# A change to a kernel

A Trainium2 kernel in Tile. Each change is traced through the code before it is run; then its result is given, and at the end why.

## The inputs

From the reference program:

~~~python
D_MODEL = 1024
BATCH = 1
SEQ = 512
DEPTH = 1
HEAD_DIM_A = 64
WIDTH_A = D_MODEL // 2
N_HEADS_A = WIDTH_A // HEAD_DIM_A
HEAD_DIM_B = 64
WIDTH_B = D_MODEL // 2
N_HEADS_B = WIDTH_B // HEAD_DIM_B
CONV_K = 5
CHUNK = 64
N_DIR = 2
N_GROUPS = 4
EXPERTS_PER_GROUP = 8
N_EXPERTS = N_GROUPS * EXPERTS_PER_GROUP
TOP_K = 2
D_EXPERT = D_MODEL // 4
N_MOD = 6
EPS = 1e-6
NEG_INF = -1e30
SPLIT_WIDTHS = (3 * WIDTH_A, WIDTH_A, 2 * N_DIR * N_HEADS_A,
                2 * WIDTH_B, WIDTH_B, WIDTH_B, 2 * N_DIR * N_HEADS_B, 2 * D_MODEL)
D_IN = sum(SPLIT_WIDTHS)
SPLIT_POINTS = tuple(sum(SPLIT_WIDTHS[: i + 1]) for i in range(len(SPLIT_WIDTHS) - 1))
kernel_name = "hybrid_gdn_mlstm_hiermoe_adaln"
~~~

The reference program's inputs, by name, type and shape:

~~~text
x: float32 [1, 512, 1024]
c: float32 [1, 1024]
ada_w: float32 [1, 1024, 6144]
ada_b: float32 [1, 6144]
norm_mix_g: float32 [1, 1024]
norm_ffn_g: float32 [1, 1024]
w_in: float32 [1, 1024, 6208]
gdn_conv_w: float32 [1, 5, 1536]
gdn_a_log: float32 [1, 2, 8]
gdn_dt_bias: float32 [1, 2, 8]
gdn_norm_g: float32 [1, 64]
mlstm_conv_w: float32 [1, 5, 1024]
mlstm_i_bias: float32 [1, 2, 8]
mlstm_f_bias: float32 [1, 2, 8]
mlstm_norm_g: float32 [1, 512]
w_branch_a: float32 [1, 512, 1024]
w_branch_b: float32 [1, 512, 1024]
w_out: float32 [1, 1024, 1024]
router_group: float32 [1, 1024, 4]
router_expert: float32 [1, 1024, 32]
w_gate: float32 [1, 32, 1024, 256]
w_up: float32 [1, 32, 1024, 256]
w_down: float32 [1, 32, 256, 1024]
final_norm_g: float32 [1024]
~~~

## The kernel

This version passes the check below. Parts that the changes do not touch are left out, as marked.

~~~python
from contextlib import ExitStack
from itertools import chain, islice
import concourse.bass as bass
import concourse.tile as tile
from concourse import mybir
F32 = mybir.dt.float32
F32R = mybir.dt.float32r
I32 = mybir.dt.int32
AF = mybir.ActivationFunctionType
OP = mybir.AluOpType
AX = mybir.AxisListType
PSUM = bass.MemoryType.PSUM
D, S, H, HD = 1024, 512, 8, 64
KD = D // 128
NT = S // 128
NCH = S // 64
NE, FE = 32, 256
EPS = 1e-6
NEG = -1e30
KEPT = ["ident", "blk64", "negf", "negb", "mskf", "mskb", "off32", "half32"]
GATE = ["anti", "tri64f", "tri64b", "tri128f", "tri128b", "sel0", "sel1", "last", "first"]
# ... lines 22 to 32 stand in the diff
    "bwh40": "v", "bwl00": "v", "bwl02": "v", "bwl03": "v", "bwl40": "v", "bwl41": "v", "ca0_0": "v", "ca0_3": "v",
    "ca1_0": "v", "ca1_2": "v", "ca1_3": "v", "cab0_1": "v", "cab0_3": "v", "cab1_0": "v", "cav2": "v", "cb3": "v",
    "cd0_0": "p", "cdb0_1": "p", "cdb0_3": "p", "cdv1": "p", "cdv2": "p", "cdv3": "p", "cxb0_3": "v", "cxb1_1": "v",
    "cxv1": "v", "cxv3": "v", "di01": "v", "di03": "a", "di12": "a", "di20": "a", "dn01": "g", "dn20": "g",
    "dn31": "g", "er00": "v", "er01": "v", "full0": "v", "full3": "g", "full4": "v", "full6": "v", "full7": "v",
# ... lines 38 to 59 left out
def make_consts():
# ... lines 61 to 64 left out
    m = {
# ... lines 66 to 75 left out
        "first": (i == 0) & (j >= 0),
# ... lines 77 to 83 left out
        "ones": np.ones((128, 128)),
        "slots": (j < 4) & (i // 32 == j) | (j == 4) * (i % 32) | (j == 5) * i,
    }
    return np.concatenate([np.asarray(m[k], np.float32) for k in CONSTS], axis=1)
def bcast_rows(ap_tensor, offset, n, parts=128):
    return bass.AP(tensor=ap_tensor, offset=offset, ap=[[0, parts], [1, n]])
# ... lines 90 to 94 left out
def _body(tc, nc, ctx, ins, out, consts_in):
    V, A, G, PE, DMA = nc.vector, nc.scalar, nc.gpsimd, nc.tensor, nc.sync
    x, w_in, ada_w = ins["x"][0], ins["w_in"][0], ins["ada_w"][0]
    pc = ctx.enter_context(tc.tile_pool(name="consts", bufs=1, side="left"))
# ... lines 99 to 101 left out
    psum = {"pool": stP.enter_context(tc.tile_pool(name="psum", bufs=1, space=PSUM)),
            "tags": {tag: (512, int(n)) for tag, n in zip(("acc", "m", "c"), eng("psum", "233", ["233", "242", "224", "323", "332"]))}}
    pdr = ctx.enter_context(tc.tile_pool(name="dram", bufs=1, space=bass.MemoryType.DRAM))
    uid = [0]
    def ps(tag, shape=None):
        uid[0] += 1
        n, b = psum["tags"][tag]
        return psum["pool"].tile([128, n], F32, name=f"ps_{tag}{uid[0]}", tag=tag, bufs=b)
    def dram(name, shape, dt=F32):
        return pdr.tile(shape, dt, name=name)
    ENGINE = {"v": V, "g": G}
    def nb(key, default, *choices):
        return eng("#" + key, default, (default,) + choices)
    def move(key, dst, src, scale=None, default="a", choices="av"):
        e = eng(key, default, choices)
        if e == "a":
            A.activation(dst, src, AF.Copy, **({} if scale is None else {"scale": scale}))
        elif scale is None:
            ENGINE[e].tensor_copy(dst, src)
        else:
            ENGINE[e].tensor_scalar(dst, src, scale, None, op0=OP.mult)
    def both(key, dst, a, b, op, default="v", choices="vg"):
        ENGINE[eng(key, default, choices)].tensor_tensor(dst, a, b, op=op)
    stS = ctx.enter_context(ExitStack())
    sm = stS.enter_context(tc.tile_pool(name="small", bufs=1, side="right"))
    rows = sm.tile([64, 128], F32, name="rows")
    DMA.dma_start(rows[56:64], ins["c"].rearrange("a (k p) -> (a k) p", p=128))
    DMA.dma_start(rows[0:48], ins["ada_b"].rearrange("a (k p) -> (a k) p", p=128))
    DMA.dma_start(rows[48:56], ins["norm_mix_g"].rearrange("a (k p) -> (a k) p", p=128))
    ident = pc.tile([128, 128], F32, name="ident")
    DMA.dma_start(ident, consts_in[:, 0:128])
    cst = sm.tile([128, len(KEPT) - 1, 128], F32, name="cst")
    C = {k: cst[:, i, :] for i, k in enumerate(KEPT[1:])}
    C["ident"] = ident
    def more_consts(pool, names):
        t = pool.tile([128, len(names), 128], F32, name="cst" + names[0])
        i0 = CONSTS.index(names[0])
        C.update({k: t[:, i, :] for i, k in enumerate(names)})
        return lambda: DMA.dma_start(t.rearrange("p a b -> p (a b)"), consts_in[:, i0 * 128:(i0 + len(names)) * 128])
    ones = pc.tile([128, 2], F32, name="ones2")
    V.memset(ones, 1.0)
    half = pc.tile([128, 16], F32, name="half")
    V.memset(half, -0.5)
    def rsqrt_small(dst, src, n):
        return G.tensor_tensor(dst, src, half[:src.shape[0], :n], op=OP.pow)
    cols = sm.tile([128, 64], F32, name="cols")
    pt = ps("m")
    PE.transpose(pt[:, :64], rows, C["ident"][:64, :64])
    V.tensor_copy(cols, pt[:, :64])
    cT = sm.tile([128, 8], F32, name="cT")
    th8 = sm.tile([128, 8], F32, name="th8")
# ... lines 153 to 158 stand in the diff
    hn_hi = ppr.tile([128, KD, S], F32R, name="hn_hi")
    hn_lo = ppr.tile([128, KD, S], F32R, name="hn_lo")
    cv = pr.enter_context(tc.tile_pool(name="conv", bufs=1, side="right"))
    stE = ctx.enter_context(ExitStack())
    load_gate_consts = more_consts(stE.enter_context(tc.tile_pool(name="gconst", bufs=1, side="right")), GATE)
    st1 = ctx.enter_context(ExitStack())
    s1 = st1.enter_context(tc.tile_pool(name="gtmp", bufs=1, side="right"))
# ... lines 166 to 168 left out
    p0 = st0.enter_context(tc.tile_pool(name="start", bufs=1, side="left"))
    xt = p0.tile([128, NT, D], F32, name="xt")
# ... lines 171 to 173 left out
    def load_w(src, n, name, first=False):
        raw = ppr.tile([128, KD, 128], F32, name=name + "_raw", tag="wraw", bufs=RAWP)
        for (s, o, m) in src:
            DMA.dma_start(raw[:, :, o:o + m], s.rearrange("(k p) n -> p k n", p=128))
        if not first:
            hi = ppr.tile([128, KD, 128], F32R, name=name + "_hi", tag="whi", bufs=nb("whi", 2, 3))
            lo = ppr.tile([128, KD, 128], F32R, name=name + "_lo", tag="wlo", bufs=nb("wlo", 2, 3))
        else:
            hi, lo = (pf.tile([128, KD, 128], F32R, name=f"{name}_{i}") for i in range(2))
        move("hi" + name, hi[:, :, :n], raw[:, :, :n], choices="avg")
        both("lo" + name, lo[:, :, :n], raw[:, :, :n], hi[:, :, :n].bitcast(F32), OP.subtract, "g")
# ... lines 185 to 193 left out
    adaw = {}
    def ada_load(q):
        adaw[q] = p0.tile([128, KD, 2, 256], F32, name=f"adaw{q}", tag="adaw", bufs=3)
        for b in range(2):
            c0 = b * D + q * 256
            DMA.dma_start(adaw[q][:, :, b], ada_w[:, c0:c0 + 256].rearrange("(k p) n -> p k n", p=128))
    times = {}
    def start(n):
        for ch in START[n]:
# ... lines 203 to 209 left out
    xnT = p0.tile([128, KD, S], F32, name="xnT")
    ss = p0.tile([128, NT], F32, name="ss")
    rst = p0.tile([128, NT], F32, name="rst")
    for t in range(NT):
        A.activation(xnT[:, 0:2].rearrange("p k s -> p (k s)"), xt[:, t], AF.Square, accum_out=ss[:, t:t + 1])
        V.tensor_scalar(ss[:, t:t + 1], ss[:, t:t + 1], 1.0 / D, EPS, op0=OP.mult, op1=OP.add)
        rsqrt_small(rst[:, t:t + 1], ss[:, t:t + 1], 1)
        move(f"xt{t}", xt[:, t], xt[:, t], rst[:, t:t + 1], choices="avg")
    for k in range(KD):
# ... lines 219 to 222 left out
    ab = sm.tile([128, 2, KD], F32, name="ab")
    ep = [ps(tag) for tag in [tag for tag in ("acc", "c", "m") for _ in range(psum["tags"][tag][1])][:5]]
    def early_part(i, q):
        (hi, lo), n = early[i]
        o = ep[i][:n]
        for k in (2 * q, 2 * q + 1):
            PE.matmul(o, hi[:, k, :n], hn_hi[:, k], start=(k == 0), stop=False)
            PE.matmul(o, hi[:, k, :n], hn_lo[:, k], start=False, stop=False)
            PE.matmul(o, lo[:, k, :n], hn_hi[:, k], start=False, stop=(k == KD - 1))
    in_order = ctx.enter_context(ExitStack())
# ... lines 233 to 248 stand in the diff
        V.scalar_tensor_tensor(ab[:, 1, k0:k0 + 2], ab[:, 1, k0:k0 + 2], 1.0,
                               cols[:, 48 + k0:50 + k0], op0=OP.add, op1=OP.mult)
        for k in (k0, k0 + 1):
            full = cv.tile([128, S], F32, name=f"full{k}", tag="cx", bufs=nb("cx", 2, 3))
            if eng(f"full{k}", "a", "avg") == "a":
                A.activation(full, xnT[:, k], AF.Identity, scale=ab[:, 1, k:k + 1], bias=ab[:, 0, k:k + 1])
# ... lines 255 to 258 left out
            both(f"hn{k}", hn_lo[:, k], full, hn_hi[:, k].bitcast(F32), OP.subtract, "v" if q == 3 else "g")
# ... lines 260 to 262 left out
    for nm, n in (("gdn_conv_w", 12), ("mlstm_conv_w", 8)):
        w = p0.tile([128, KD, 2, 256], F32, name="cwr" + nm, tag="adaw", bufs=3).rearrange("p k b n -> p (k b n)")
        DMA.dma_start(w[:5, 0:n * 128], ins[nm][0])
# ... lines 266 to 274 left out
    def proj_tile(c0):
# ... lines 276 to 279 left out
        p = ps("acc")
        for k in range(KD):
            PE.matmul(p, hi[:, k], hn_hi[:, k], start=(k == 0), stop=False)
            PE.matmul(p, hi[:, k], hn_lo[:, k], start=False, stop=False)
            PE.matmul(p, lo[:, k], hn_hi[:, k], start=False, stop=(k == KD - 1))
# ... lines 285 to 287 left out
    A.activation(gT, p[:64], AF.Copy)
# ... lines 289 to 294 left out
    for i, nm in enumerate(("gdn_dt_bias", "mlstm_f_bias", "mlstm_i_bias", "gdn_a_log")):
        a = ins[nm]
        DMA.dma_start(bias[:, i], bass.AP(tensor=a.tensor, offset=a.offset, ap=[[0, 128], [1, 16]]))
# ... lines 298 to 301 left out
    def bb(i, d):
        return bias[:, i, d * 8:d * 8 + 8].unsqueeze(1).to_broadcast([128, NT, H])
    for d in range(2):
# ... lines 305 to 307 left out
        A.activation(bet[:, d], gv[:, :, 0, d, 1], AF.Tanh, scale=0.5)
    V.tensor_scalar(zz[:, 1], zz[:, 1], -1.0, None, op0=OP.mult)
    V.tensor_scalar(bet, bet, 0.5, 0.5, op0=OP.mult, op1=OP.add)
# ... lines 311 to 313 left out
    A.activation(az, az, AF.Exp, scale=-1.0)
    ea = s1.tile([128, 16], F32, name="ea")
    A.activation(ea, bias[:, 3], AF.Exp)
    A.activation(az, az, AF.Ln, bias=1.0)
    V.scalar_tensor_tensor(zf, zf, 0.0, az, op0=OP.max, op1=OP.add)
    V.tensor_scalar(ea, ea, -1.0, None, op0=OP.mult)
    V.tensor_tensor(zz[:, 0], zz[:, 0], ea.rearrange("p (d h) -> p d h", d=2).unsqueeze(2).to_broadcast([128, 2, NT, H]),
# ... lines 321 to 327 left out
    for d, (t64, t128) in enumerate((("tri64f", "tri128f"), ("tri64b", "tri128b"))):
# ... lines 329 to 336 left out
    for c in range(2):
        p = ps("m")
        PE.matmul(p[:, :192], C[f"sel{c}"], y1.rearrange("p q d t h -> p (q d t h)"), start=True, stop=True)
        pv = p[:, :192].rearrange("p (qd t hp hh) -> p qd t hp hh", qd=6, t=NT, hp=4)
        for hh in range(2):
            pr_ = slice(hh * 64, hh * 64 + 64)
            dst = pk.rearrange("p q d hp (t c) -> p (q d) t hp c", c=2)
# ... lines 344 to 355 left out
    tmp = s1.tile([128, NT, 2, 16], F32, name="yrow")
# ... lines 357 to 383 left out
    def mlstm_scalars():
        st1 = ctx.enter_context(ExitStack())
        s1 = st1.enter_context(tc.tile_pool(name="mtmp", bufs=1, side="left"))
        apd = s1.tile([128, 2, NT, 40], F32, name="apd")
        G.memset(apd, 0.0)
        aa = sm.tile([128, 2, NT, H], F32, name="aa")
        V.tensor_tensor(aa, ii, yb, op=OP.subtract)
# ... lines 391 to 419 left out
        pv = p[:, :480].rearrange("p (k t c) -> p k t c", k=3, t=NT)
# ... lines 421 to 455 left out
        for _ in range(n):
# ... lines 457 to 463 left out
        A.activation(th, p, AF.Tanh, scale=0.5)
# ... lines 465 to 487 left out
        A.activation(th, ac, AF.Tanh, scale=0.5)
        sh = (lambda a: a.rearrange("p (n c) -> p n c", n=NCH)) if len(dst.shape) == 3 else (lambda a: a)
        V.scalar_tensor_tensor(dst, sh(th), 1.0, sh(ac), op0=OP.add, op1=OP.mult)
# ... lines 491 to 520 left out
    def gdn_pair(hp):
# ... lines 522 to 527 left out
        for j, col0 in ((0, 512), (1, 0)):
            p = proj_tile(col0 + hp * 128)
            nm = f"{j}_{hp}"
# ... lines 531 to 542 left out
        A.activation(nrm, nrm, AF.Exp, scale=-0.5)
# ... lines 544 to 575 left out
    def gdn_value(hp):
        p = proj_tile(1024 + hp * 128)
        nm = f"v{hp}"
# ... lines 579 to 584 left out
    for o in ORDER_A:
        if o == "x":
            mrow, aa, emt, ew, spb = mlstm_scalars()
# ... lines 588 to 592 left out
        for _ in g_:
# ... lines 594 to 642 left out
    pmd = stM.enter_context(tc.tile_pool(name="modw", bufs=1, side="right"))
# ... lines 644 to 649 left out
    def mod_chunk(q):
# ... lines 651 to 655 left out
        if way == "v":
            acc = pmd.tile([128, 256], F32, name=f"ac{q}", tag="ac", bufs=nb("ac", 1, 2))
# ... lines 658 to 671 left out
        if way != "v":
# ... lines 673 to 675 left out
            acc = wt[0][:, 0]
# ... lines 677 to 691 left out
    pb = stB.enter_context(tc.tile_pool(name="mlstm", bufs=1, side="right"))
# ... lines 693 to 695 left out
    def mlstm_pair(hp):
# ... lines 697 to 706 left out
        to = pb.tile([128, S], F32, name=f"to{hp}", tag="to", bufs=nb("to", 1, 2))
        A.activation(to, p, AF.Tanh, scale=0.5)
# ... lines 709 to 740 left out
        tot = pb.tile([128, 2, 2, NT, 65], F32, name=f"tot{hp}", tag="tot", bufs=nb("tot", 1, 2))
# ... lines 742 to 819 left out
        V.scalar_tensor_tensor(to, to, 1.0, p, op0=OP.add, op1=OP.mult)
# ... lines 821 to 829 left out
    def prep():
# ... lines 831 to 854 left out
        off = C["off32"][:, 0:64]
# ... lines 856 to 897 left out
    def scan():
        px_ = stC.enter_context(tc.tile_pool(name="scan", bufs=1, side="left"))
        z = None
        for s in range(NCH):
# ... lines 902 to 907 left out
            def rows(hh):
# ... lines 909 to 927 left out
            if s < NCH - 1:
                p = ps("c")
                pu = p.rearrange("p (d a j) -> p d a j", d=2, a=4)
# ... lines 931 to 983 left out
            p = ps("acc")
# ... lines 985 to 993 left out
    def first_branch():
        for hp in range(4):
# ... lines 996 to 1003 left out
            V.tensor_reduce(r, s2, axis=AX.X, op=OP.add)
            V.tensor_scalar(r, r, 1.0 / 64, EPS, op0=OP.mult, op1=OP.add)
            rsqrt_small(r, r, NCH)
            both(f"on{hp}", o, o, r.unsqueeze(2).to_broadcast([128, NCH, 64]), OP.mult)
            zv = zg.rearrange("p (n c) -> p n c", c=64)
            def gated(hh, n, m, res):
                z = zv[halves[hh], n:n + m]
                V.tensor_tensor(z, z, res, op=OP.mult)
            exchange(lambda n, both: oa[:, hp, n:min(n + 2, NCH)].rearrange("p n c -> p (n c)") if both
                     else oa[halves[1], hp, n], gated)
# ... lines 1014 to 1020 left out
    def operands():
        while stored and not unprojected[0]:
            i = stored.pop(0)
# ... lines 1024 to 1027 left out
    def second_branch():
        def merge(j, p):
# ... lines 1030 to 1033 left out
            both(f"yl{j}", yT[1][:, j], mg, yT[0][:, j].bitcast(F32), OP.subtract)
# ... lines 1035 to 1040 left out
    for c, n in (("p", 5), ("s", 8), ("g", 20), ("m", 28), ("d", 16)):
        for _ in range(n - ORDER_B.count(c) - ORDER_C.count(c) - (ORDER_A.count(c) if c == "g" else 0)):
# ... lines 1043 to 1046 left out
    hh = [pE.tile([128, 2, D], F32, name=f"h1{j}", tag="h1", bufs=2) for j in range(2)]
    h1 = [hh[t // 2][:, t % 2] for t in range(NT)]
    low = ctx.enter_context(tc.tile_pool(name="low", bufs=1, side="left"))
    LOW = {"la": 2}
    LOWQ = ("la", "la", "lb", "lc")
    stY = ctx.enter_context(ExitStack())
    pya = stY.enter_context(tc.tile_pool(name="yacc", bufs=1, side="left"))
    yacc = [h1[j // 2][:, j % 2 * S:j % 2 * S + S] for j in range(KD)]
# ... lines 1055 to 1060 left out
    for c in "mgfd":
        while take(todo[c], 1):
            pass
# ... lines 1064 to 1068 left out
    yT = [pY.tile([128, KD, S], F32R, name=f"yT{i}") for i in range(2)]
    modb = pY.tile([128, D], F32, name="modb")
    DMA.dma_start(modb, bass.AP(tensor=mdr.tensor, offset=mdr.offset + 2 * D, ap=[[0, 128], [1, D]]))
    pO = stY.enter_context(tc.tile_pool(name="outw", bufs=1, side="left"))
    def load_out():
        raws = []
        for q in range(4):
            raw = low.tile([128, 2, 512], F32, name=f"wor{q}", tag=LOWQ[q], bufs=LOW.get(LOWQ[q], 1))
            DMA.dma_start(raw, ins["w_out"][0][q * 256:q * 256 + 256, 0:512]
                          .rearrange("(k p) n -> p k n", p=128))
            raws.append(raw)
        return raws
    def out_weights(raws):
        w = []
        for q, raw in enumerate(raws):
# ... lines 1084 to 1086 left out
            both(f"wol{q}", lo, raw, hi.bitcast(F32), OP.subtract, "g")
            w.append((hi, lo))
        return w
    for _ in chain(operands(), second_branch()):
        pass
    wo = [out_weights(load_out())]
    for t in range(NT):
# ... lines 1094 to 1100 stand in the diff
    stW = ctx.enter_context(ExitStack())
    pw = stW.enter_context(tc.tile_pool(name="expw", bufs=1, side="right"))
    RAW = 9
    EXTRA = 4
    def weight_tile(nm):
        return pw.tile([128, 2048], F32, name="wr" + nm, tag="wraw", bufs=RAW)
    def load_part(r, e, c):
        if c == 2:
            DMA.dma_start(r.rearrange("p (e k n) -> p e k n", e=1, k=2), ins["w_down"][0, e].rearrange("e (k p) n -> p e k n", p=128))
        else:
            for b, nm in enumerate(("w_gate", "w_up")):
                DMA.dma_start(r[:, b * 1024:b * 1024 + 1024], ins[nm][0, e]
                              .rearrange("e (p k) n -> p (e k n)", p=128)[:, c * 1024:c * 1024 + 1024])
    WTS = {}
    h1d = dram("h1d", [S, D])
    order = []
# ... lines 1117 to 1122 stand in the diff
            return weight_tile(nm)
        pool, tag, n = ((pwx, "wx", EXTRA) if j < RAW + EXTRA else (pE, "h1", 2) if j < PLACES - 1 else (pw3, "w3", 1))
        return pool.tile([128, 2048], F32, name="wr" + nm, tag=tag, bufs=n)
    def load_ahead(limit):
        while len(WTS) < min(limit, len(order)):
# ... lines 1128 to 1134 stand in the diff
    G.iota(iot, pattern=[[1, 256]], base=0, channel_multiplier=0, allow_small_or_imprecise_dtypes=True)
    slots = kept([128, 8], "slots")
    zero = kept([128, 32], "zero")
    V.memset(zero, 0.0)
    acol = kept([128, 2, KD], "acol")
    DMA.dma_start(acol, mdr[0:2].rearrange("i (p k) -> p i k", p=128))
    ss = kept([128, NT], "ss2")
    e12 = kept([128, NT, 2, 4, 8], "e12")
# ... lines 1143 to 1148 stand in the diff
    pgr = kept([128, NT], "pgr")
    wv = kept([128, 2, NT], "wv")
    off = kept([128, NT + 1, 32], "off")
    V.memset(off[:, 0], 0.0)
    cslot, oslot = (kept([128, 32], nm) for nm in ("cslot", "oslot"))
# ... lines 1154 to 1157 left out
    rw = prl.tile([128, KD, 36], F32, name="rw")
# ... lines 1159 to 1172 left out
    mcol = prl.tile([128, 2, KD], F32, name="mcol")
    V.tensor_copy(mcol.rearrange("p i k -> p (i k)"), p[:, :16])
    rws = prl.tile([128, KD, 36], F32, name="rws")
    V.tensor_tensor(rws, rw, mcol[:, 1].unsqueeze(2).to_broadcast([128, KD, 36]), op=OP.mult)
    rwt = prl.tile([128, 36], F32, name="rwt")
    V.tensor_reduce(rwt, rws.rearrange("p k n -> p n k"), axis=AX.X, op=OP.add)
    V.tensor_tensor(rw, rw, mcol[:, 0].unsqueeze(2).to_broadcast([128, KD, 36]), op=OP.mult)
    p = ps("m")
    PE.matmul(p[:, :36], C["ones"], rwt, start=True, stop=True)
# ... lines 1182 to 1187 left out
    V.tensor_scalar(rev, iot[:, 0:32], -1.0, 64.0, op0=OP.mult, op1=OP.add)
    V.tensor_scalar(modb, modb, 0.5, None, op0=OP.mult)
    pcnt = ps("m")
    trir, onesr = (prt.tile([128, 128], F32R, name=nm) for nm in ("trir", "onesr"))
    A.activation(trir, C["tri128s1"], AF.Copy)
    A.activation(onesr, C["ones"], AF.Copy)
# ... lines 1194 to 1206 left out
    def norm_scale(t):
        sc = ss[:, t:t + 1]
        V.tensor_scalar(sc, s2[:, 1, t:t + 1], s2[:, 0, t:t + 1], 1.0 / D, op0=OP.add, op1=OP.mult)
        rsqrt_small(sc, sc, 1)
    def split_x(t, pool, tags, bufs):
        xv = h1[t].rearrange("q (p k) -> q k p", k=KD)
        hi, lo = (pool.tile([128, 1024], F32R, name=f"x{i}_{t}", tag=tags[i], bufs=bufs[i])
                  .rearrange("q (k p) -> q k p", k=KD) for i in range(2))
        if t < 2:
            full = prl.tile([128, 1024], F32, name=f"xf{t}").rearrange("q (k p) -> q k p", k=KD) if t == 0 else xf[0]
            xf.append(full)
            A.activation(full, xv, AF.Copy, scale=ss[:, t:t + 1])
            A.activation(hi, full, AF.Copy)
            G.tensor_tensor(lo, full, hi.bitcast(F32), op=OP.subtract)
        else:
            A.activation(hi, xv, AF.Copy, scale=ss[:, t:t + 1])
            yield
            V.scalar_tensor_tensor(lo, xv, ss[:, t:t + 1], hi.bitcast(F32), op0=OP.mult, op1=OP.subtract)
        xs[t] = hi, lo
        yield
    def choose(t):
        def small(shape, name, dt=F32):
            return prt.tile(shape, dt, name=f"{name}_{t}", tag=name, bufs=2)
# ... lines 1230 to 1235 left out
        gq, gi, q, at = small([128, 4], "gq"), small([128, 1], "gi"), small([128, 32], "q"), small([128, 1], "at")
        V.tensor_reduce(gmx[:, t:t + 1], gl, axis=AX.X, op=OP.max)
        yield
        V.scalar_tensor_tensor(gq, gl, gmx[:, t:t + 1], rev[:, 0:4], op0=OP.is_ge, op1=OP.mult)
        yield
        V.tensor_reduce(gi, gq, axis=AX.X, op=OP.max)
# ... lines 1242 to 1271 left out
        for _ in main:
# ... lines 1273 to 1275 left out
        for _ in others:
            pass
    def rank(t, es):
# ... lines 1279 to 1288 left out
        V.tensor_reduce(rowf, row, axis=AX.X, op=OP.add)
# ... lines 1290 to 1296 left out
    def project(c, t, part, p):
        ts = slice(t * 128, t * 128 + 128)
        for k in part:
# ... lines 1300 to 1302 left out
            PE.matmul(p, yT[1][:, k, ts], hi[:, k % 2], start=False, stop=(k == KD - 1))
    def residual(c, t, p, E, lead=0):
        for _ in range(lead):
            yield
        cs_ = slice(c * 512, c * 512 + 512)
# ... lines 1308 to 1314 left out
    in_order.enter_context(tc.manual_schedule(engines={mybir.EngineType.PE, mybir.EngineType.Activation,
                                                       mybir.EngineType.DVE, mybir.EngineType.Pool}))
    hT, es, ohs, xs, parts, xf = {}, {}, {}, {}, {}, []
    def out_split(q):
# ... lines 1319 to 1321 left out
        both(f"ol{q}", lo, raw, hi.bitcast(F32), OP.subtract, "g" if q == 1 else "v")
        wo[1].append((hi, lo))
    wo.append([])
    for i in range(2 * NT):
        (c, t), (c1, t1) = divmod(i, NT), divmod(i - 1, NT)
        p = ps("acc")
# ... lines 1328 to 1335 left out
        if c and t >= 2:
            rank(t - 2, es[t - 2])
# ... lines 1338 to 1341 left out
        if c1 == 0 and i >= 1:
            V.tensor_scalar(s2[:, 0, t1:t1 + 1], s2[:, 0, t1:t1 + 1], D * EPS, None, op0=OP.add)
            V.tensor_copy(lg[:, t1], pl[:, t1 * 36:t1 * 36 + 36])
        res = residual(c, t, p, ENGINE[eng(f"res{c}{t}", "v" if t == NT - 1 else "g", "vg")])
        if c and t >= 1:
            others = [res]
            if t >= 2:
                cx = columns(t - 2), split_x(t - 2, low, ("la", ("lb", "lc")[t - 2]), (2, 1))
                others += cx
            if t == NT - 1:
                last2 = choose(t - 1)
                for _ in range(3):
                    next(last2)
# ... lines 1355 to 1363 left out
    xall = pm.tile([128, KD, 2 * S + SEG], F32, name="xall")
    banks = [0]
    def bank(t, k2):
        p = ps(("c", "c", "acc", "c", "acc")[banks[0] % 5])
# ... lines 1368 to 1372 left out
    def dispatch(t, engines, ready=(), part=range(4)):
        for k2, engine in zip(part, engines):
            p = ready[k2] if k2 in ready else bank(t, k2)
            for k in range(2):
# ... lines 1377 to 1380 left out
                else:
                    A.activation(xo, po, AF.Identity, scale=acol[:, 0, kk:kk + 1], bias=acol[:, 1, kk:kk + 1])
                yield
    pwx = stX.enter_context(tc.tile_pool(name="expw2", bufs=1, side="left"))
    load_ahead(RAW + EXTRA)
    ready = {}
    pwd = None
    def route_dispatch():
        for t in range(NT):
# ... lines 1390 to 1396 stand in the diff
            yield
    def route_columns():
        for t in range(2, NT):
            yield from columns(t)
    def route_ranks():
        for t in range(2, NT):
            rank(t, es[t])
            yield
    def route_counts():
        pv = pcnt[:, 0:384].rearrange("p (t e) -> p t e", t=NT)
        V.tensor_copy(cnt, pv[:, :, 32:64])
        yield
        V.scalar_tensor_tensor(base, cnt, -1.0, pv[:, :, 64:96], op0=OP.mult, op1=OP.add)
        yield
# ... lines 1411 to 1416 stand in the diff
        V.tensor_tensor(ge, lg[:, :, 0:4], gmx.unsqueeze(2).to_broadcast([128, NT, 4]), op=OP.subtract)
        yield
    def route_zero():
        G.memset(xall[:, :, 2 * S:], 0.0)
        yield
    def route_scale():
        norm_scale(NT - 1)
        yield
    def route_logits_in():
        nonlocal pwd
        hT[1, NT - 1] = logits_in(NT - 1, 1)
        stT.close()
        pwd = stX.enter_context(tc.tile_pool(name="expd", bufs=1, side="left"))
        yield
# ... lines 1431 to 1437 stand in the diff
        next(steps[ch], None)
    run(*steps.values())
    stR.close()
    stP.close()
    psum["pool"] = ctx.enter_context(tc.tile_pool(name="psum2", bufs=1, space=PSUM))
# ... lines 1443 to 1445 left out
    px = stX.enter_context(tc.tile_pool(name="expx", bufs=1, side="left"))
    gt2 = px.tile([128, 768], F32, name="gt2")
    for i, (n, w) in enumerate(((64, 512), (64, 512), (32, 256), (32, 256), (32, 256), (32, 256))):
        r, c, o = ((i, 0, i * 512) if i < 2 else (i - 2, 512, (i - 2) * 256))
        DMA.dma_start(gt2[r * n:r * n + n, c:c + w], bass.AP(tensor=mdr.tensor, offset=mdr.offset + 3 * D + o, ap=[[0, n], [1, w]]))
    ybuf = dram("ybuf", [2 * S, D])
# ... lines 1452 to 1458 stand in the diff
        vs = nc.values_load_multi_w_load_instructions(
            cols, engines=[mybir.EngineType.Activation], min_val=0, max_val=2 * S,
            skip_runtime_bounds_check_because=skip)[1]
        for t in range(NT):
            o = slice(t * SEG, t * SEG + SEG)
            if len(vs) > NT:
# ... lines 1465 to 1472 stand in the diff
                if n == 64:
                    for b in range(2):
                        PE.matmul(p[64 * b:64 * b + 64, 0:256], xg[:, kk, 0:64], r[:, b], **f)
# ... lines 1476 to 1511 stand in the diff
                                    in_=y, in_offset=None, bounds_check=parts * 2 * S - 1, oob_is_err=False).ins
    def t32(nm, n=32):
        return px.tile([128, n], F32, name=nm)
    jcol, pcol = slots[:, 4:5], slots[:, 5:6]
# ... lines 1516 to 1532 stand in the diff
            for j in range(2, parts):
# ... lines 1534 to 1543 stand in the diff
            V.tensor_tensor(big, src, slots[:, 0:NT].unsqueeze(2).to_broadcast([128, NT, 32]), op=OP.mult)
            yield
            V.tensor_reduce(dst, big.rearrange("p t e -> p e t"), axis=AX.X, op=OP.add)
            yield
        V.tensor_tensor(big, local, base, op=OP.subtract)
        yield
        V.tensor_tensor(big, big, off[:, 0:NT], op=OP.add)
        yield
        V.tensor_tensor(big, big, first.unsqueeze(1).to_broadcast([128, NT, 32]), op=OP.add)
# ... lines 1553 to 1557 left out
        rowf = tmp[:, 0:NT * 2]
        V.tensor_reduce(rowf, e2.rearrange("p t i e -> p (t i) e"), axis=AX.X, op=OP.add)
# ... lines 1560 to 1564 left out
        V.tensor_reduce(pgr, ge, axis=AX.X, op=OP.add)
        yield
        V.tensor_tensor(e21, m12[:, :, 1], m12[:, :, 0], op=OP.subtract)
# ... lines 1568 to 1578 left out
        V.tensor_tensor(wv[:, 1], wv[:, 0], e21, op=OP.mult)
        yield
        V.tensor_reduce(most, cnt.rearrange("p t e -> p e t"), axis=AX.X, op=OP.max)
        yield
        V.tensor_scalar(bstart, most, float(SEG), None, op0=OP.is_gt)
# ... lines 1584 to 1589 stand in the diff
            V.scalar_tensor_tensor(bend, most, float(SEG * b), bend, op0=OP.is_gt, op1=OP.add)
            yield
        V.tensor_tensor(bstart, bstart, bend, op=OP.mult)
        yield
        V.tensor_tensor_scan(bend, bstart, zero, 0.0, op0=OP.add, op1=OP.add)
        yield
        V.tensor_tensor(bstart, bend, bstart, op=OP.subtract)
        yield
# ... lines 1598 to 1614 stand in the diff
        if 0 <= l < NE - 2:
# ... lines 1616 to 1637 stand in the diff
    DMA.dma_start(fg, bass.AP(tensor=ins["final_norm_g"].tensor, offset=ins["final_norm_g"].offset, ap=[[0, 128], [1, D]]))
    rr = [pw.tile([128, 2048], F32, name=f"rr{t}", tag="wraw", bufs=RAW).rearrange("p (i d) -> p i d", i=2) for t in range(NT)]
    hb = [pw.tile([128, 2048], F32, name=f"hb{j}", tag="wraw", bufs=RAW).rearrange("p (t d) -> p t d", t=2) for j in range(2)]
    for j in range(2):
        DMA.dma_start(hb[j], h1d[j * 256:j * 256 + 256].rearrange("(t p) d -> p t d", p=128))
    nblk = nc.values_load(nvi[0:1, 0:1], min_val=0, max_val=NV, skip_runtime_bounds_check_because=skip)
    with tc.For_i(0, nblk, 1) as i:
        num = t32("num", 1)
        V.tensor_copy(num, iot[:, bass.ds(i, 1)])
        one = most
        V.tensor_scalar(one, bend, num, None, op0=OP.is_le)
        ef = t32("ef", 1)
        V.tensor_reduce(ef, one, axis=AX.X, op=OP.add)
        ei = px.tile([128, 1], I32, name="ei")
        V.tensor_scalar(ei, ef, float(NE - 1), None, op0=OP.min)
        V.tensor_scalar(one, iot[:, 0:32], ef, None, op0=OP.is_equal)
        def of_expert(nm, table):
            v = t32(nm, 1)
            V.tensor_tensor(tmp, one, table, op=OP.mult)
            V.tensor_reduce(v, tmp, axis=AX.X, op=OP.add)
            return v
        b0 = of_expert("b0", bstart)
        V.tensor_tensor(b0, num, b0, op=OP.subtract)
        V.tensor_scalar(b0, b0, float(SEG), None, op0=OP.mult)
        jj = t32("jj", 1)
        V.tensor_tensor(jj, jcol, b0, op=OP.add)
        V.tensor_tensor(big, base, one.unsqueeze(1).to_broadcast([128, NT, 32]), op=OP.mult)
        c0 = t32("c0", NT)
        V.tensor_reduce(c0, big, axis=AX.X, op=OP.add)
        V.scalar_tensor_tensor(c0, iot[:, 0:NT], 256.0, c0, op0=OP.mult, op1=OP.add)
        ci = px.tile([128, NT], I32, name="ci")
        V.tensor_scalar(ci, c0, b0, 2.0 * S, op0=OP.add, op1=OP.min)
        ix = px.tile([128, 1], I32, name="ixv")
        far = of_expert("far", cslot)
        V.tensor_scalar(far, far, jj, 4096.0, op0=OP.is_le, op1=OP.mult)
        for nm, table in (("r0", oslot), ("r1", first)):
            V.tensor_tensor(far, far, of_expert(nm, table), op=OP.add)
        V.tensor_tensor(ix, far, jj, op=OP.add)
        ev = nc.values_load(ei[0:1, 0:1], engines=[mybir.EngineType.SP], min_val=0, max_val=NE - 1,
                            skip_runtime_bounds_check_because=skip)
        raw = [weight_tile(f"v_{c}") for c in range(3)]
        for c in range(3):
            load_part(raw[c], bass.ds(ev, 1), c)
        gtv = pwx.tile([128, 2048], F32, name="gtv", tag="wx", bufs=EXTRA)[:, 0:D]
        DMA.dma_start(gtv, bass.AP(tensor=mdr.tensor, offset=mdr.offset + 3 * D, ap=[[0, 128], [1, D]]))
        x_in = low.tile([128, KD, NT * SEG], F32, name="xgv", tag="lc", bufs=1)
        expert_in(ci[0:1], x_in)
        pu = ps("m")
        for kk in range(KD):
            r = raw[kk // 4].rearrange("p (b k n) -> p b k n", b=2, k=4)[:, :, kk % 4]
            PE.matmul(pu.rearrange("q (b n) -> q b n", b=2), x_in[:, kk], r, start=(kk == 0), stop=(kk == KD - 1))
        act = low.tile([128, KD, NT * SEG], F32, name="actv", tag="lb", bufs=1).rearrange("p k n -> p (k n)")[:, 0:FE]
        A.activation(act, pu[:, 0:FE], AF.Tanh, scale=0.5)
        V.scalar_tensor_tensor(act, act, 1.0, pu[:, 0:FE], op0=OP.add, op1=OP.mult)
        V.tensor_tensor(act, act, pu[:, FE:2 * FE], op=OP.mult)
# ... lines 1693 to 1695 left out
        atv = pwd.tile([128, KD, XW], F32, name="atv", tag="dh", bufs=1).rearrange("p k n -> p (k n)")[:, 0:256]
        A.activation(atv, p[:, 0:256], AF.Copy)
        p = ps("d")
        for j in range(2):
            for c in range(2):
                PE.matmul(p[:, c * 512:(c + 1) * 512], atv[:, j * 128:j * 128 + 128],
                          raw[2][:, j * D + c * 512:j * D + (c + 1) * 512], start=(j == 0), stop=(j == 1))
        y = low.tile([128, D], F32, name="yv", tag="la", bufs=2)
        V.tensor_tensor(y, p, gtv, op=OP.mult)
        write(y, ix)
    for t in range(NT):
        for i in range(2):
            G.indirect_dma_start(out=rr[t][:, i], out_offset=None, in_=ybuf,
                                 in_offset=bass.IndirectOffsetOnAxis(ap=rowi[:, t, i:i + 1], axis=0))
    s4 = t32("s4", 2)
    hv = [hb[t // 2][:, t % 2] for t in range(NT)]
    ctx.enter_context(tc.manual_schedule(engines={mybir.EngineType.Activation, mybir.EngineType.DVE,
                                                  mybir.EngineType.Pool}))
    def add(t, i, c=slice(0, D)):
        V.scalar_tensor_tensor(hv[t][:, c], rr[t][:, i, c], wv[:, i, t:t + 1], hv[t][:, c], op0=OP.mult, op1=OP.add)
    def scale(t):
        sc = ss[:, t:t + 1]
        V.tensor_scalar(sc, sc, 1.0 / D, EPS, op0=OP.mult, op1=OP.add)
        rsqrt_small(sc, sc, 1)
    def store(t, ap, c=slice(0, D)):
        DMA.dma_start(out[0, t * 128:(t + 1) * 128, c], ap)
    last = NT - 1
    for t in range(last):
        add(t, 0)
        if t:
            scale(t - 1)
            A.activation(rr[t - 1][:, 0], hv[t - 1], AF.Copy, scale=ss[:, t - 1:t])
# ... lines 1728 to 1774 left out
~~~

## The check

Each version is built for the chip and then run in the instruction-level simulator with its race detector on. The run must end, and the outputs must be finite and agree with the reference within bounds. A version can fail by a data race, a semaphore race, a deadlock, NaN or inf, wrong values, a read of memory that it has not written, or a refusal by the build. The simulator fills memory that was never written with NaN and refuses most reads of bytes that still belong to an earlier tile. Tile gives a tile its slot at its first write; tiles of one tag take their slots in the order in which the code first writes them, while other ready work may be reordered; a deadlock over slots is found when the kernel is built. The race detector takes semaphore waits and drains, with what follows from them, as order. Queue order serves between TensorE's matmuls and transposes, except in the row-tile case below; on another engine it does not order a compute instruction's write after an earlier compute instruction's read, whatever the distance. It also counts as data races, when nothing orders them, two engines on one PSUM bank and 32-partition quadrant, reads included; two matmuls from different row tiles of one tiling mode into one bank and quadrant; and two Pool instructions in which different Q7 cores both read or both write the same 16 partitions, the cores being counted from each operand's start partition. A wait on an engine's compute instruction covers its earlier compute instructions. Most reads of SBUF or PSUM bytes last written under another tensor's name are refused, padding included.

## Change 1, to the kernel above

~~~diff
--- before.py
+++ after.py
@@ -22,11 +22,11 @@
 ROUTE = ["tri128s1", "ones", "slots"]
 CONSTS = KEPT + GATE + ROUTE
 NCONST = 128 * len(CONSTS)
-START = "a|awwwqaq2011aq200q210|w|123w433|4|344".split("|")
+START = "aa|awwqaqwq01201201q20|w|123w433|4|344".split("|")
 ORDER_A = "00001011x111222434530375236323672"
 ORDER_B = "dggggggggggggmggmppppdmddmpmmgmsdgsmdmmgdsmdmmsddmdsmdmsmddgsmdmgmmdmsmgm"
 ORDER_C = "ffmffbmmffbbfbmf"
-ROUTE_ORDER = "cBccccckLckDckBcDcscccSkcDDDOcCSCDDDrCSDXKDCKDCCCCKDCCCCDKCCYCDCCCDrDXKYDKDKZDGKTDDTDDDTTDDDDDDDD"
+ROUTE_ORDER = "cBccccckLXckDckBcDcsccckcDDDOXcCCDDDrCDKDCYKDCCCCKDCCCCDKCCCDCCCDrDYKDKDKZDKTTTDTGDTDTDTDTDDDDDD"
 GORDER = list(range(4,20))+list(range(4))
 CHOICE = {
     "#cb": 2, "#dn": 3, "#ib": 2, "#iq": 3, "#kq": 3, "#mb": 2, "#mu": 3, "#rn": 3, "bh5": "v", "bh6": "v",
@@ -153,6 +153,13 @@
     A.activation(th8, cols[:, 56:64], AF.Tanh, scale=0.5)
     V.scalar_tensor_tensor(cT, th8, 1.0, cols[:, 56:64], op0=OP.add, op1=OP.mult)
     V.tensor_scalar(cT, cT, 0.5, None, op0=OP.mult)
+    quarter = pc.tile([128, 1], F32, name="quarter")
+    V.memset(quarter, 0.0)
+    for j in range(4):
+        V.memset(quarter[32 * j:32 * j + 1], 1.0)
+    def condition(p, w, k0, n):
+        for j in range(4):
+            PE.matmul(p[32 * j:32 * j + 32, 0:n], cT[:, k0 + j:k0 + j + 1].to_broadcast([128, 32]), w(k0 + j), start=(k0 == 0), stop=(k0 + 4 == KD))
     gg = sm.tile([128, 4, NCH, 64], F32, name="gg")
     pr = ctx.enter_context(ExitStack())
     ppr = pr.enter_context(tc.tile_pool(name="proj", bufs=1, side="right"))
@@ -233,16 +240,15 @@
     in_order.enter_context(tc.manual_schedule(engines={mybir.EngineType.PE}))
     def modulation(q):
         p = ps("m")
+        for k0 in (0, 4):
+            condition(p, lambda k: adaw[q][:, k].rearrange("p b n -> p (b n)"), k0, 512)
         acc = p0.tile([128, 2, 256], F32, name=f"adac{q}", tag="adac", bufs=2)
-        for k in range(KD):
-            if k == 0:
-                V.tensor_scalar(acc, adaw[q][:, k], cT[:, k:k + 1], None, op0=OP.mult)
-            else:
-                V.scalar_tensor_tensor(acc, adaw[q][:, k], cT[:, k:k + 1], acc, op0=OP.mult, op1=OP.add)
+        A.activation(acc.rearrange("p b n -> p (b n)"), p, AF.Copy)
+        p = ps("m")
         for b in range(2):
             for j in range(2):
                 PE.matmul(p[:, b * 2 + j:b * 2 + j + 1], acc[:, b, j * 128:(j + 1) * 128],
-                          ones[:, 0:1], start=True, stop=True)
+                          quarter, start=True, stop=True)
         k0 = 2 * q
         V.tensor_tensor(ab[:, :, k0:k0 + 2], p[:, 0:4].rearrange("p (b j) -> p b j", b=2),
                         cols[:, 0:16].rearrange("p (b k) -> p b k", b=2)[:, :, k0:k0 + 2], op=OP.add)
@@ -1094,7 +1100,8 @@
         DMA.dma_start(h1[t], x[t * 128:t * 128 + 128])
     pr.close()
     stS.close()
-    CAP = 96
+    CAP, NARROW = 96, 64
+    FIXED, WIDE = 8, 12
     SEG = 32
     NV = 2 * (2 * S // SEG)
     pk = ctx.enter_context(tc.tile_pool(name="routed", bufs=1, side="right"))
@@ -1117,6 +1124,7 @@
     for e in range(NE + 1):
         order += ([(e, 0), (e, 1)] if e < NE else []) + [(e - 1, 2)] * (e > 0)
     PLACES = RAW + EXTRA + 3
+    which = {}
     def slot(nm, i):
         j = i % PLACES
         if j < RAW:
@@ -1128,7 +1136,10 @@
             i = len(WTS)
             e, c = order[i]
             WTS[e, c] = slot(f"{e}_{c}", i)
-            load_part(WTS[e, c], slice(e, e + 1), c)
+            if e >= FIXED and e not in which:
+                which[e] = nc.values_load(eid[0:1, e:e + 1], engines=[mybir.EngineType.SP], min_val=0, max_val=NE - 1,
+                                          skip_runtime_bounds_check_because="a permutation of the experts")
+            load_part(WTS[e, c], slice(e, e + 1) if e < FIXED else bass.ds(which[e], 1), c)
     def kept(shape, name, dt=F32):
         return pk.tile(shape, dt, name=name)
     iot = kept([128, 256], "iot")
@@ -1143,6 +1154,9 @@
     cnt = kept([128, NT, 32], "cnt")
     base = kept([128, NT, 32], "base")
     local = kept([128, NT, 32], "local")
+    eid = kept([128, 32], "eid", I32)
+    colsp = kept([128, 32, 2 * NT], "colsp", I32)
+    G.memset(colsp[0:1], 0)
     cols = kept([128, 32, 2 * NT], "cols", I32)
     ge, e21 = kept([128, NT, 4], "ge"), kept([128, NT], "e21")
     m12 = kept([128, NT, 2], "m12")
@@ -1390,7 +1404,7 @@
             yield from dispatch(t, [eng(f"di{t}{k2}", dflt, "av") for k2, dflt in enumerate(("aaav", "aava", "vava", "vava")[t])],
                                 ready if t == 0 else ())
     def route_input(t):
-        yield from split_x(t, *((low, ("la", "lb"), (2, 1)) if t < NT - 1 else (pwd, ("dh", "dl"), (1, 1))))
+        yield from split_x(t, *((low, ("la", "lb"), (2, 1)) if t == NT - 1 else (pwd, ("dh", "dl"), (1, 1))))
     def route_banks():
         for k2 in (0, 1):
             ready[k2] = bank(0, k2)
@@ -1411,6 +1425,11 @@
         V.scalar_tensor_tensor(cols.rearrange("p e t -> p t e")[:, 0:NT], iot[:, 0:NT].unsqueeze(2).to_broadcast([128, NT, 32]), 256.0,
                                base, op0=OP.mult, op1=OP.add)
         yield
+        for t in range(NT):
+            V.tensor_tensor(off[:, t + 1], off[:, t], cnt[:, t], op=OP.add)
+            yield
+        V.tensor_scalar(cols.rearrange("p e t -> p t e")[:, NT:], off[:, 0:NT], float(CAP), None, op0=OP.min)
+        yield
         V.tensor_copy(local, pv[:, :, 0:32])
         yield
     def route_groups():
@@ -1431,7 +1450,7 @@
     def route_logits_out():
         logits_out(NT - 1, 1, hT[1, NT - 1])
         yield
-    steps = {"S": iter(()), "B": route_banks(), "L": route_logits_in(), "O": route_logits_out(), "s": route_scale(),
+    steps = {"B": route_banks(), "L": route_logits_in(), "O": route_logits_out(), "s": route_scale(),
              "c": last2, "k": cx[0], "D": route_dispatch(), "X": route_input(NT - 2), "Y": route_input(NT - 1), "r": route_ranks(), "C": choose(NT - 1),
              "K": route_columns(), "T": route_counts(), "G": route_groups(), "Z": route_zero()}
     for ch in ROUTE_ORDER:
@@ -1452,7 +1471,7 @@
     skip = "the tables are built on the chip from counts that add up to 2*S"
     XW = CAP + SEG
     xin = [pool.tile([128, KD, XW], F32, name=f"xin{i}", tag=tag, bufs=1)
-           for i, (pool, tag) in enumerate(((low, "lc"), (low, "lb"), (pwd, "dh"), (pwd, "dl")))]
+           for i, (pool, tag) in enumerate(((low, "lc"), (pwd, "dh"), (pwd, "dl"), (low, "lb")))]
     for x_ in xin:
         G.memset(x_, 0.0)
     def expert_in(cols, xg):
@@ -1465,8 +1484,8 @@
                 o = bass.ds(nc.s_assert_within(vs[NT + t], 0, CAP, skip_runtime_bounds_check_because="the table is bounded by CAP")
                             if t else 0, SEG)
             A.activation(xg[:, :, o], xall[:, :, bass.ds(vs[t], SEG)], AF.Copy)
-    def up(p, xg, w):
-        for n in (64, 32):
+    def up(p, xg, w, wide):
+        for n in (64, 32)[:1 + wide]:
             for kk in range(KD):
                 r = w[kk // 4].rearrange("p (b k n) -> p b k n", b=2, k=4)[:, :, kk % 4]
                 f = dict(start=(kk == 0), stop=(kk == KD - 1))
@@ -1476,36 +1495,40 @@
                 else:
                     for g in range(4):
                         PE.matmul(p[32 * g:32 * g + 32, 256:384], xg[:, kk, 64:96], r[:, g // 2, g % 2 * 128:g % 2 * 128 + 128], **f)
-    def activate(p, nm):
-        act = px.tile([64, 384], F32, name="act" + nm, tag="act", bufs=2)
-        A.activation(act, p[0:64, 0:384], AF.Tanh, scale=0.5)
-        V.scalar_tensor_tensor(act, act, 1.0, p[0:64, 0:384], op0=OP.add, op1=OP.mult)
-        V.tensor_tensor(act, act, p[64:128, 0:384], op=OP.mult)
+    def activate(p, nm, wide):
+        n = 384 if wide else 256
+        act = px.tile([64, 384], F32, name="act" + nm, tag="act", bufs=1)[:, 0:n]
+        A.activation(act, p[0:64, 0:n], AF.Tanh, scale=0.5)
+        V.scalar_tensor_tensor(act, act, 1.0, p[0:64, 0:n], op0=OP.add, op1=OP.mult)
+        V.tensor_tensor(act, act, p[64:128, 0:n], op=OP.mult)
         return act
-    def turn(act, nm):
+    def turn(act, nm, wide):
         p = ps("m")
-        pv = p[:, 0:2 * CAP].rearrange("p (j c) -> p j c", j=2)
+        n = CAP if wide else NARROW
+        pv = p[:, 0:2 * n].rearrange("p (j c) -> p j c", j=2)
         i64 = C["ident"][0:64, 0:64]
         for j in range(2):
             PE.matmul(pv[:, j, 0:64], act[:, j * 128:j * 128 + 128], i64, start=True, stop=True)
-        PE.matmul(pv[:, :, 64:96], act[:, 256:384], i64, start=True, stop=True)
-        at = px.tile([128, 2, CAP], F32, name="at" + nm, tag="at", bufs=2)
+        if wide:
+            PE.matmul(pv[:, :, 64:96], act[:, 256:384], i64, start=True, stop=True)
+        at = px.tile([128, 2, CAP], F32, name="at" + nm, tag="at", bufs=2)[:, :, 0:n]
         A.activation(at, pv, AF.Copy)
         return at
-    def down(at, w):
+    def down(at, w, wide):
         p = ps("d")
         for j in range(2):
             for c in range(2):
                 PE.matmul(p[64 * c:64 * c + 64, 0:512], at[:, j, 0:64], w[:, j * D + c * 512:j * D + c * 512 + 512],
                           start=(j == 0), stop=(j == 1))
-        for j in range(2):
+        for j in range(2 if wide else 0):
             for c in range(4):
                 PE.matmul(p[32 * c:32 * c + 32, 512:768], at[:, j, 64:96], w[:, j * D + c * 256:j * D + c * 256 + 256],
                           start=(j == 0), stop=(j == 1))
         return p
-    def gated(p, nm):
-        y = low.tile([128, D], F32, name="y" + nm, tag="la", bufs=2)[:, 0:768]
-        V.tensor_tensor(y, p[:, 0:768], gt2, op=OP.mult)
+    def gated(p, nm, wide):
+        n = 768 if wide else 512
+        y = low.tile([128, D], F32, name="y" + nm, tag="la", bufs=2)[:, 0:n]
+        V.tensor_tensor(y, p[:, 0:n], gt2[:, 0:n], op=OP.mult)
         return y
     def write(y, ix, parts=1):
         return G.indirect_dma_start(out=ybuf.rearrange("r (a n) -> (r a) n", a=parts), out_offset=bass.IndirectOffsetOnAxis(ap=ix, axis=0),
@@ -1516,17 +1539,11 @@
     tot = off[:, NT]
     big = px.tile([128, NT, 32], F32, name="big")
     first = t32("first")
-    idx = px.tile([128, 2, 32], I32, name="idx")
+    idx, idxp = (px.tile([128, 2, 32], I32, name=nm) for nm in ("idx", "idxp"))
     bend, bstart = t32("bend"), t32("bstart")
     nvi = px.tile([128, 1], I32, name="nvi")
     tmp, most, num2 = t32("tmp"), t32("most"), t32("num2", 2)
-    def tables():
-        for t in range(NT):
-            V.tensor_tensor(off[:, t + 1], off[:, t], cnt[:, t], op=OP.add)
-        V.tensor_scalar(cols.rearrange("p e t -> p t e")[:, NT:], off[:, 0:NT], float(CAP), None, op0=OP.min)
-    def tables2():
-        V.tensor_tensor_scan(first, tot, zero, 0.0, op0=OP.add, op1=OP.add)
-        V.tensor_tensor(first, first, tot, op=OP.subtract)
+    def rows_of(idx, tot, first, s=slice(0, NE)):
         for i, (n, s0) in enumerate(((64, 0), (32, 64))):
             parts = 128 // n
             V.tensor_scalar(num2[:, 0:1], pcol, float(n), None, op0=OP.is_ge)
@@ -1534,10 +1551,43 @@
                 V.scalar_tensor_tensor(num2[:, 0:1], pcol, float(n * j), num2[:, 0:1], op0=OP.is_ge, op1=OP.add)
             V.scalar_tensor_tensor(num2[:, 1:2], num2[:, 0:1], -float(n), pcol, op0=OP.mult, op1=OP.add)
             V.tensor_scalar(num2[:, 1:2], num2[:, 1:2], float(s0), None, op0=OP.add)
-            V.tensor_scalar(tmp, tot, num2[:, 1:2], 16384.0, op0=OP.is_le, op1=OP.mult)
-            V.tensor_tensor(tmp, tmp, first, op=OP.add)
-            V.tensor_scalar(tmp, tmp, num2[:, 1:2], float(parts), op0=OP.add, op1=OP.mult)
-            V.tensor_scalar(idx[:, i], tmp, num2[:, 0:1], None, op0=OP.add)
+            V.tensor_scalar(tmp[:, s], tot[:, s], num2[:, 1:2], 16384.0, op0=OP.is_le, op1=OP.mult)
+            V.tensor_tensor(tmp[:, s], tmp[:, s], first[:, s], op=OP.add)
+            V.tensor_scalar(tmp[:, s], tmp[:, s], num2[:, 1:2], float(parts), op0=OP.add, op1=OP.mult)
+            V.tensor_scalar(idx[:, i, s], tmp[:, s], num2[:, 0:1], None, op0=OP.add)
+            yield
+    rank, over, perm, prod = t32("rank"), t32("over"), t32("perm", 32 * (NE - FIXED)), t32("prod", 32 * (NE - FIXED))
+    totp, firstp = t32("totp"), t32("firstp")
+    perm, prod = (x_.rearrange("p (s e) -> p s e", e=32) for x_ in (perm, prod))
+    def order_of_steps():
+        V.tensor_scalar(over, iot[:, 0:32], float(FIXED), None, op0=OP.is_lt)
+        V.scalar_tensor_tensor(over, tot, float(NARROW), over, op0=OP.is_gt, op1=OP.max)
+        V.tensor_tensor_scan(bstart, over, zero, 0.0, op0=OP.add, op1=OP.add)
+        V.scalar_tensor_tensor(tmp, iot[:, 0:32], bstart[:, 31:32], bstart, op0=OP.add, op1=OP.subtract)
+        V.scalar_tensor_tensor(rank, bstart, -1.0, tmp, op0=OP.add, op1=OP.subtract)
+        V.tensor_tensor(rank, rank, over, op=OP.mult)
+        V.tensor_tensor(rank, rank, tmp, op=OP.add)
+        V.tensor_tensor(perm, rank.unsqueeze(1).to_broadcast([128, NE - FIXED, 32]),
+                        iot[:, FIXED:32].unsqueeze(2).to_broadcast([128, NE - FIXED, 32]), op=OP.is_equal)
+        yield from permuted(tmp, iot[:, 0:32], slice(0, 1))
+        V.tensor_copy(eid[0:1, FIXED:], tmp[0:1, FIXED:])
+    def permuted(dst, table, rows=slice(0, 128)):
+        V.tensor_tensor(prod[rows], perm[rows], table[rows].unsqueeze(1).to_broadcast([rows.stop, NE - FIXED, 32]), op=OP.mult)
+        yield
+        V.tensor_reduce(dst[rows, FIXED:], prod[rows], axis=AX.X, op=OP.add)
+        yield
+    def tables():
+        one = slice(0, 1)
+        for t in range(NT):
+            yield from permuted(tmp, base[:, t], one)
+            V.tensor_scalar(colsp[one, FIXED:, t], tmp[one, FIXED:], 256.0 * t, None, op0=OP.add)
+            if t:
+                yield from permuted(tmp, off[:, t], one)
+                V.tensor_scalar(colsp[one, FIXED:, NT + t], tmp[one, FIXED:], float(CAP), None, op0=OP.min)
+        yield from permuted(totp, tot)
+        yield from permuted(firstp, first)
+        yield from rows_of(idxp, totp, firstp, slice(FIXED, NE))
+        yield from late_tables()
     rowi = kept([128, NT, 2], "rowi", I32)
     def late_tables():
         for dst, src in ((cslot, cnt), (oslot, off[:, 0:NT])):
@@ -1584,6 +1634,12 @@
         yield
         V.scalar_tensor_tensor(bstart, tot, float(CAP), bstart, op0=OP.is_gt, op1=OP.max)
         yield
+        V.tensor_scalar(rank, rank, float(WIDE), None, op0=OP.is_ge)
+        yield
+        V.scalar_tensor_tensor(rank, tot, float(NARROW), rank, op0=OP.is_gt, op1=OP.mult)
+        yield
+        V.tensor_tensor(bstart, bstart, rank, op=OP.max)
+        yield
         V.tensor_scalar(bend, most, float(SEG), 1.0, op0=OP.is_gt, op1=OP.add)
         yield
         for b in range(2, 128 // SEG):
@@ -1598,17 +1654,22 @@
         V.tensor_copy(nvi, bend[:, 31:32])
         yield
     at, py, wrote = {}, {}, []
-    tables()
     for i in range(2):
-        expert_in(cols[0:1, i], xin[i % 4])
-    tables2()
+        expert_in(cols[0:1, i], xin[i])
+    for _ in order_of_steps():
+        pass
+    V.tensor_tensor_scan(first, tot, zero, 0.0, op0=OP.add, op1=OP.add)
+    V.tensor_tensor(first, first, tot, op=OP.subtract)
+    for _ in rows_of(idx, tot, first):
+        pass
     def finish(l):
-        y = gated(py.pop(l), f"{l}")
-        for i, c in enumerate((slice(0, 512), slice(512, 768))):
-            wrote.append(write(y[:, c], idx[:, i, l:l + 1], 2 + 2 * i))
+        wide = l < WIDE
+        y = gated(py.pop(l), f"{l}", wide)
+        for i, c in enumerate((slice(0, 512), slice(512, 768))[:1 + wide]):
+            wrote.append(write(y[:, c], (idx if l < FIXED else idxp)[:, i, l:l + 1], 2 + 2 * i))
             if len(wrote) > 1:
                 tc.declare_no_dep(wrote[-1], wrote[-2], reason="the experts' rows are disjoint, and so are an expert's slots")
-    late = late_tables()
+    late = tables()
     done = 0
     for e in range(NE + 1):
         b, l = e - 1, e - 2
@@ -1616,22 +1677,24 @@
             finish(l)
         if e < NE:
             pu = ps("m")
-            up(pu, xin[e % 4], [WTS[e, c] for c in range(2)])
+            up(pu, xin[e % 4], [WTS[e, c] for c in range(2)], e < WIDE)
             done += 2
             load_ahead(PLACES + done)
-            act = activate(pu, f"{e}")
+            act = activate(pu, f"{e}", e < WIDE)
             if e + 2 < NE:
-                expert_in(cols[0:1, e + 2], xin[(e + 2) % 4])
-            for _ in range(3 if e > 4 else 0):
+                expert_in((cols if e + 2 < FIXED else colsp)[0:1, e + 2], xin[(e + 2) % 4])
+            for _ in range(3):
                 next(late, None)
         if b >= 0:
-            py[b] = down(at[b], WTS[b, 2])
+            py[b] = down(at[b], WTS[b, 2], b < WIDE)
             done += 1
             load_ahead(PLACES + done)
             if b >= NE - 2:
                 finish(b)
         if e < NE:
-            at[e] = turn(act, f"{e}")
+            at[e] = turn(act, f"{e}", e < WIDE)
+            for _ in range(0 if e > 8 else 2):
+                next(late, None)
     run(late)
     in_order.close()
     fg = pw.tile([128, 2048], F32, name="fg", tag="wraw", bufs=RAW)[:, 0:D]
~~~

### Trace

1. Hunks in order.
   - Strings `START` and `ROUTE_ORDER`: order of ada loads, weight loads, modulations, early parts and routing steps.
   - `quarter`, `condition`; `modulation` now uses two `m` banks and `adac`.
   - Constants `NARROW`, `FIXED`, `WIDE`; `which`; dynamic weight index from `eid` on SP.
   - New `eid`, `colsp` in pool `routed`.
   - `route_input` swaps `pwd` and `low` tags; `off` and the second half of `cols` move into `route_counts`; "S" is removed.
   - `xin` tags permuted; `up`, `activate`, `turn`, `down`, `gated` gain `wide`; `act` goes to one buffer.
   - `idxp`, `rank`, `over`, `perm`, `prod`, `totp`, `firstp`; generators `rows_of`, `order_of_steps`, `permuted`, `tables`.
   - `late_tables` adds the narrow overflow; the main loop uses `colsp`, `idxp` and new counts of `next(late)`.

2. `START`. New "aa", then "awwqaqwq01201201q20". Three `a` precede the first `q`, the fourth follows it. `adaw` has `bufs=3`, so the fourth load needs `adaw[0]`, whose readers (`condition` of q=0) are already traced. Three `w` precede the digits 0, 1, 2. Digits: 0 occurs 4 times, 1 is 3+1, 2 is 2+1+1, 3 is 1+2+1, 4 is 1+1+2. All five early tiles get four parts. The third "0" needs modulation 2, which is the third `q`; the fourth "0" comes after the fourth `q`. The order closes.

3. `condition`. Is the arithmetic equal to the old one? For j=0..3 the output is `p[32j:32j+32, 0:512]`; k=j with `start=True`, then k=4+j with `stop=True`. By the Trainium skill's PSUM page, a start clears a whole bank only on the quadrants written, so the four column groups in one bank do not clear each other. Every row of quadrant j holds the sum over partitions for k=j and 4+j. `quarter` is 1.0 at partitions 0, 32, 64, 96 and 0 elsewhere, so the second product adds the four quadrants once each: all eight k. K is 128 rows throughout, so there is one row tile and no row-tile collision. The stationary is a step-0 read of an SBUF column, 32 wide, fp32; a repeated source names no foreign bytes. The four one-row memsets start on quadrant boundaries, after the full memset that Tile orders.

4. Banks and slots there. `ep` takes five tiles of `acc` (2) and `c` (3), leaving three `m` banks; modulation takes two in turn. The first is released by the ACT copy, which waits only for PE work already traced. `adac` is fully written by that copy before PE reads it. No cycle.

5. `ROUTE_ORDER`. Does X use `pwd` while it is None? `route_input` is a generator, so its argument is evaluated at the first X, which directly follows L, and L sets `pwd`. "S" does not occur in the new string. X occurs twice (hi, then lo and `xs[2]`).
   Does Y wait for slots whose readers are traced later? Of the x tiles, Y takes the third `la` and the second `lb`, hence x0's. `dispatch` yields eight times per t; bank (0,3) is made at the seventh D. Ten D precede the first Y, so all PE reads of x0 are traced. The second Y comes after D number 16; bank (2,0) is D 17 and bank (3,0) is D 25. `ss` column 3 comes from "s", earlier.

6. X now writes `dh` before O reads `hT[1,3]`. If `hT` lay in the pool closed by `stT.close()`, that would matter. The allocation of `hT`, and the call of `norm_scale(2)`, are in omitted lines; no fault is shown by printed ones.

7. `route_counts`. `off[:, 0]` was memset, then four adds, then `cols[..., NT:]`, then `local`. T stands after the second r and `run` drains the rest, so `cols` is complete before `expert_in(cols[0:1, 0], ...)`. `pcnt` is held a little longer, but `stP.close()` follows the drain.

8. `rank` is rebound from a function to a tile. All calls of the function, in the projection loop and in `route_ranks`, run before the rebinding. Closed.

9. Permutation. `over` is 1 for e<8 or tot>64; `bstart` is its inclusive count. Over experts get `bstart-1`, so 0..7 keep their steps. Others get total + e - `bstart`, the total plus the earlier non-over experts. Ranks form a permutation. `perm[s,e]` tests rank = s+8; the sum with `iot` gives the expert id. For e=8 and nothing else over: bstart is 8, tmp is 8+8-8=8, correct. Shapes are [128,24,32], and [1,24,32] with `rows.stop` = 1.

10. Dynamic weights. Loads before the main loop reach 16 entries at most by `PLACES`, the last (5,1). Step e=2 with done=8 reaches entry 24, (8,0), the first read of `eid[0:1, 8]`. `order_of_steps` is exhausted before the loop, so `eid[0:1, 8:]` is already written. SP waits on DVE work that waits on no later load. Part (e,2) uses the same `which[e]`, and the access form `bass.ds(..., 1)` is the one that the variable loop uses.

11. `colsp`. Who writes column NT? Only `G.memset(colsp[0:1], 0)`, and its right value is 0. The others need 2+4+4+4=14 yields, so the last store is issued at call 15. `expert_in(colsp[0:1, 8])` occurs at e=6, after 6 x 5 = 30 calls. `idxp` needs 14+4+2=20 yields; `finish(8)` is at e=10, after 45+3=48 calls. `totp` and `firstp` are read only from column 8, the part written. Values are base+256t, ending below 2S+SEG, the width of `xall`.

12. Narrow steps. `(64, 32)[:1 + wide]` leaves n=64. `up` writes columns 0:256, `activate` reads 0:256, `turn` writes 0:128 of its bank and reads them, `down` writes 0:512 and `gated` reads 0:512. Nothing reads the unwritten columns. One write is made, and consecutive writes name disjoint rows. Slots past 64 of a late expert: `rank` becomes (rank>=12)*(tot>64), and the max into `bstart` sends that expert through the variable loop, which rewrites rows after the main writes. `rank` is destroyed only after `perm` exists.

13. `act` with one buffer: `turn(act[e])` is traced before `activate` of e+1. PE reads it without needing a later ACT write. `xin` tags: lc, dh, dl and lb each follow dispatched x tiles; the later `xgv`, `actv`, `atv` come after the last step.

14. Space. `px` gains two 3072-byte tiles, `rank`, `over`, `totp`, `firstp` (512) and `idxp` (256): 6912 bytes, less 1536 for `act`. `routed` gains 1152. The total cannot be formed from the printed lines; this remains a risk.

15. Weighing. The riskiest new access is `colsp` and `eid` read into registers; steps 10 and 11 close both by call counts. What stays open is the space sum and the hidden pool of `hT`. No printed line leads to a failure, so the forecast is that the version passes.

Verdict before the run: it passes the check (chance of passing: 77 in 100).

### Result

The version passed the check. It also gave the right result on a Trainium2 chip.

## Why change 1 passed

A near version read memory that it had not written, or went out of bounds:

~~~text
RuntimeError: Attempt to read data for sbuf tensor colsp_5140 (id: 566) accessed memory that's potentially conflicting with
  - egw_583 (line 375, 
~~~

From that version to this one:

~~~diff
--- before.py
+++ after.py
@@ -1157,4 +1157,5 @@
     eid = kept([128, 32], "eid", I32)
     colsp = kept([128, 32, 2 * NT], "colsp", I32)
+    G.memset(colsp[0:1], 0)
     cols = kept([128, 32, 2 * NT], "cols", I32)
     ge, e21 = kept([128, NT, 4], "ge"), kept([128, NT], "e21")
~~~

`tables` stores into the second half of `colsp` only under `if t:`, so column `NT`, index 4, of every expert gets no value from it. `expert_in((cols if e + 2 < FIXED else colsp)[0:1, e + 2], ...)` still hands the whole eight-entry row to `nc.values_load_multi_w_load_instructions`. The entry for t=0 is loaded, although the slice then takes the constant 0 for it (`if t else 0`). In this version `G.memset(colsp[0:1], 0)` writes those bytes under the name `colsp`, and Tile orders the later V stores and the register loads after it. `cols` needs no such line: its stores fill `[:, 0:NT]` and `[:, NT:]` whole.

The near version differs by that one line. Its message names `colsp` as the tensor read and `egw` as the tile whose bytes still lie there. The reading instruction is not shown, so index 4 is the likely entry; every other entry of rows 8 to 31 is stored before the first such load at e=6. The rule, from the check and the message: most reads of SBUF or PSUM bytes last written under another tensor's name are refused, this one among them, even if the value goes unused.

The chip run had the memset. How a chip would treat the missing line was not run; the printed code discards that value.

The trace in hindsight. Step 11 decided it: it asked who writes column `NT` and found only the memset. Its counts hold: 14 yields then the last store at call 15, against 30 calls before e=6; 20 yields for `idxp`, against 48 calls before `finish(8)`.

Step 15 is false: "steps 10 and 11 close both by call counts". Step 10 closes `eid` because `order_of_steps` is exhausted before the loop, and column `NT` is closed by the memset, not by any count.

The space totals recount to 6912, 1536 and 1152 bytes. Step 6 rested on left-out lines (where `hT` is allocated) and step 14 on an unformed total; the pass settles both for the build and the simulator.

To carry over. When a table is copied into a new tile by guarded stores, list every entry that a whole-row register load reads and find its writer under that name, including entries whose value the code then ignores.
